# A change to a kernel

A Trainium2 kernel in raw Bass. Each change is traced through the code before it is run; then its result is given, and at the end why.

## The inputs

From the reference program:

~~~python
D_MODEL = 1024
BATCH = 1
SEQ = 512
DEPTH = 2
CHUNK = 64
Q_BLOCK = 128
N_MEM = 256
MAX_STREAM_OFFSET = 4096
LN_EPS = 1e-5
RMS_EPS = 1e-6
DA_HEAD_DIM = 64
DA_V_DIM = 2 * DA_HEAD_DIM
DA_WIDTH = D_MODEL // 2
DA_HEADS = DA_WIDTH // DA_V_DIM
DA_QK = 2 * DA_HEADS * DA_HEAD_DIM
ROPE_THETA = 10000.0
RW_HEAD_DIM = 64
RW_WIDTH = D_MODEL // 4
RW_HEADS = RW_WIDTH // RW_HEAD_DIM
RW_DECAY_RANK = 32
RW_AAA_RANK = 32
RW_GATE_RANK = 64
RW_IN = 3 * RW_WIDTH + RW_DECAY_RANK + RW_AAA_RANK + RW_GATE_RANK
RW_SPLITS = tuple(int(v) for v in np.cumsum([RW_WIDTH, RW_WIDTH, RW_WIDTH, RW_DECAY_RANK, RW_AAA_RANK]))
RW_DECAY_SCALE = math.exp(-0.5)
RW_LNX_EPS = 64e-5
S5_WIDTH = D_MODEL - DA_WIDTH - RW_WIDTH
S5_GROUP_CH = 16
S5_GROUPS = S5_WIDTH // S5_GROUP_CH
S5_STATE = 64
MIX_WIDTH = DA_WIDTH + RW_WIDTH + S5_WIDTH
IN_SIZES = (DA_QK, DA_QK, DA_WIDTH, RW_IN, S5_WIDTH)
IN_WIDTH = sum(IN_SIZES)
IN_SPLITS = tuple(int(v) for v in np.cumsum(IN_SIZES)[:-1])
~~~

The reference program's inputs, by name, type and shape:

~~~text
x: float32 [1, 512, 1024]
mem: float32 [1, 256, 1024]
positions: int32 [1, 512]
w_in: float32 [2, 1024, 2688]
da_lam_q1: float32 [2, 64]
da_lam_k1: float32 [2, 64]
da_lam_q2: float32 [2, 64]
da_lam_k2: float32 [2, 64]
da_subln_g: float32 [2, 128]
rw_mu: float32 [2, 896]
rw_w0: float32 [2, 256]
rw_w2: float32 [2, 32, 256]
rw_a0: float32 [2, 256]
rw_a2: float32 [2, 32, 256]
rw_g2: float32 [2, 64, 256]
rw_k_k: float32 [2, 256]
rw_k_a: float32 [2, 256]
rw_r_k: float32 [2, 4, 64]
rw_lnx_g: float32 [2, 256]
rw_lnx_b: float32 [2, 256]
s5_a_re: float32 [2, 16, 64]
s5_a_im: float32 [2, 16, 64]
s5_b_re: float32 [2, 16, 64, 16]
s5_b_im: float32 [2, 16, 64, 16]
s5_c_re: float32 [2, 16, 16, 64]
s5_c_im: float32 [2, 16, 16, 64]
s5_d: float32 [2, 256]
s5_log_step: float32 [2, 16]
s5_glu_w: float32 [2, 256, 256]
s5_glu_b: float32 [2, 256]
s5_out_g: float32 [2, 256]
w_out: float32 [2, 1024, 1024]
ln1_g: float32 [2, 1024]
ln1_b: float32 [2, 1024]
ca_wq: float32 [2, 1024, 1024]
ca_wkv: float32 [2, 1024, 2048]
ca_wo: float32 [2, 1024, 1024]
ln2_g: float32 [2, 1024]
ln2_b: float32 [2, 1024]
ffn_w_up: float32 [2, 1024, 5632]
ffn_conv_w: float32 [2, 3, 2816]
ffn_conv_b: float32 [2, 2816]
ffn_w_down: float32 [2, 2816, 1024]
ln3_g: float32 [2, 1024]
ln3_b: float32 [2, 1024]
~~~

## The kernel

This version passes the check below. Parts that the changes do not touch are left out, as marked.

~~~python
import math
from contextlib import ExitStack
import numpy as np
import concourse.bass as bass
from concourse import mybir
DEPTH, D, T = 2, 1024, 512
P = 128
KT, NT = D // P, T // P
DA_HEADS, DA_W = 4, 512
RW_W, RW_IN, RW_TILES = 256, 896, 7
S5_W, S5_GROUPS, S5_STATE, S5_CH = 256, 16, 64, 16
S5_TILES = S5_GROUPS * S5_STATE // P
# ... lines 13 to 15 left out
FT = D_FF // P
# ... lines 17 to 42 left out
S1 = {}
S2 = {}
# ... lines 45 to 50 left out
S1_N = _rows(S1, [("ffn_conv_w", 3 * FT), ("ffn_conv_b", FT)])
S2_N = _rows(S2, [("rw_mu", 7), ("rw_w0", 2), ("rw_a0", 2), ("rw_k_k", 2), ("rw_k_a", 2), ("rw_r_k", 2),
# ... lines 53 to 59 left out
def constants():
# ... lines 61 to 86 left out
    lam = np.zeros((DEPTH, 2), np.float32)
    for l in range(DEPTH):
        lam[l] = 0.8 - 0.6 * math.exp(-0.3 * l), 1.0 - (0.8 - 0.6 * math.exp(-0.3 * l))
# ... lines 90 to 93 left out
def build(nc, io):
    f32, f32r, u32, i32 = mybir.dt.float32, mybir.dt.float32r, mybir.dt.uint32, mybir.dt.int32
    ALU, ACT, AX = mybir.AluOpType, mybir.ActivationFunctionType, mybir.AxisListType
    ctx = ExitStack()
    with ctx:
# ... lines 99 to 106 left out
        K = sb("consts", [P, C_W])
        col1, col2, col3 = sb("col1", [P, S1_N]), sb("col2", [P, S2_N]), sb("col3", [P, 24])
        stat = sb("stat", [P, NT, 40])
        lamc = sb("lamc", [P, 4])
        s5c = sb("s5c", [P, 24, S5_TILES])
# ... lines 112 to 128 left out
        PR = view(6144, RW_TILES, T + 2)
        uT = view(9744, 2, T)
        lrw = view(10768, RW_W)
        bn = view(11024, 2, S5_TILES, S5_CH)
        cn = view(11280, 2, 2, P)
# ... lines 134 to 140 left out
        S = WK + 6144
        cT = view(S, 4, P)
# ... lines 143 to 155 left out
        rw = {n: view(R + 512 * i, T) for i, n in enumerate(
# ... lines 157 to 175 left out
        sheet = view(0, 3, P)
        lamr = view(512, 6, 64)
# ... lines 178 to 180 left out
        ident, ones, bones, rot = (K[:, c:c + P] for c in (C_ID, C_ONE, C_BONE, C_ROT))
# ... lines 182 to 187 left out
        S = {}
        def ev(name):
            if name not in S:
                S[name] = sem(name)
            return S[name]
        for i in range(8):
# ... lines 194 to 200 stand in the diff
                     "rw_cum", "rw_decay", "rw_kmod", "rw_rk", "rw_r", "rw_hat", "rw_bonus", "hT_rw", "attn_max", "attn_p", "attn_rs", "hT_da", "rope_done", "ln_var",
                     "ln_hat", "ln_out_dve", "ln_out_pool", "ca_max", "ca_p", "ffn_a", "ffn_c", "ffn_s", "sheets", "lam_in", "lam_exp",
                     "lam_row", "s5_col_v", "s5_col_a"):
            ev(name)
# ... lines 205 to 207 left out
        def raises(name):
            S[name].n += 1
            return S[name].h, 1
        def latest(name):
            return S[name].h, S[name].n
        def bank(g):
            return banks[groups[g][0]]
        def fills(g):
            return S[f"bank{groups[g][0]}_filled"].h, 1
        def filled(g):
            return S[f"bank{groups[g][0]}_filled"].h, groups[g][1] + 1
        def empties(g):
            return S[f"bank{groups[g][0]}_emptied"].h, 1
        def emptied(g):
            return S[f"bank{groups[g][0]}_emptied"].h, groups[g][1] + 1
        def free_for(g):
            return S[f"bank{groups[g][0]}_emptied"].h, groups[g][1]
# ... lines 225 to 274 left out
        def _(pe):
# ... lines 276 to 281 left out
            def take_bank(g, kind="turn"):
                pool = state["pools"][kind]
                b = pool.pop(0)
                pool.append(b)
                assert g not in groups, g
                groups[g] = (b, state["uses"][b])
                state["uses"][b] += 1
                return banks[b]
            mm = nc.tensor.matmul
# ... lines 291 to 370 left out
            def s5_out(j):
                ct, jj = j // 4, j % 4
# ... lines 373 to 490 left out
            def rwkv(j):
# ... lines 492 to 519 left out
                def to_tokens(nm):
                    src = {"A": rw["A"], "v": PR[:, 4 + j, 2:], "Bh": rw["Bh"], "Kh": rw["Kh"]}[nm]
# ... lines 522 to 604 left out
                for par in range(2):
# ... lines 606 to 609 left out
                    for hh in range(2):
# ... lines 611 to 614 left out
                        for i in range(NT):
                            c = slice(256 + i * CH, 256 + (i + 1) * CH)
                            mm(ps[out, c], bT_[rows, i, hc], U(hh, i, rows), start=True, stop=False)
                            ins = mm(ps[out, c], kT_[rows, i, hc], vT_[rows, i, hc], start=False, stop=True)
                    ins.then_inc(*fills(g))
# ... lines 620 to 623 left out
                for c in range(1, NCH - 1):
                    for hh in range(2):
                        r = slice(64 * hh, 64 * hh + 64)
                        g = f"S{j}{c}{hh}"
                        ps = take_bank(g)
                        pe.wait_ge(*free_for(g))
                        mm(ps[r, 0:CH], rG[r, c * CH:(c + 1) * CH], rS[r, c * CH:(c + 1) * CH], start=True, stop=True).then_inc(*fills(g))
# ... lines 631 to 634 left out
                for hh in range(2):
                    r = slice(64 * hh, 64 * hh + 64)
                    g = f"Y{j}{hh}"
                    ps = take_bank(g)
                    pe.wait_ge(*free_for(g))
                    for i in range(NT):
                        c = slice(i * P, (i + 1) * P)
                        mm(ps[r, c], U(hh, i), mRB[:, hh, c], start=i == 0, stop=False, skip_group_check=True)
                        mm(ps[r, c], vT_[:, i, r], mRK[:, hh, c], start=False, stop=False, skip_group_check=True)
                    for c in range(1, NCH):
                        cc = slice(c * CH, (c + 1) * CH)
                        ins = mm(ps[r, cc], rS[r, cc], rQ[r, cc], start=False, stop=c == NCH - 1, skip_group_check=True)
                    ins.then_inc(*fills(g))
                for hh in range(2):
                    pe.wait_ge(*emptied(f"Y{j}{hh}"))
                ps = take_bank(f"ym{j}")
                pe.wait_ge(*free_for(f"ym{j}"))
                mm(ps[:, :], bones, rY, start=True, stop=True).then_inc(*fills(f"ym{j}"))
                pe.wait_ge(S["rw_ysq"].h, j + 1)
                ps = take_bank(f"yv{j}")
                pe.wait_ge(*free_for(f"yv{j}"))
                mm(ps[:, :], bones, rw["t1"], start=True, stop=True).then_inc(*fills(f"yv{j}"))
            def memory_values():
                for h in range(2):
                    out = [take_bank(f"mv{m}{h}", "between") for m in range(MT)]
                    for m in range(MT):
                        pe.wait_ge(*free_for(f"mv{m}{h}"))
                    for half in range(2):
                        c, w = next_chunk()
                        pe.wait_ge(*low_done(c))
                        for m in range(MT):
                            for k in range(4):
                                kk = 4 * half + k
                                ins = product(out[m][:, :], part(memT, ALL, kk, slice(m * P, (m + 1) * P)), part(w, ALL, k), kk == 0, kk == KT - 1)
                                if kk == KT - 1:
                                    ins.then_inc(*fills(f"mv{m}{h}"))
# ... lines 671 to 675 left out
            def cross():
                values = memory_values()
                todo = [(h, i) for h in range(MEM_HEADS) for i in range(NT)]
                def scores(n):
                    h, i = todo[n]
                    g = f"cs{h}{i}"
                    ps = take_bank(g)
                    pe.wait_ge(*free_for(g))
                    for k in range(2):
                        ins = mm(ps[:, 0:N_MEM], q2[:, 2 * h + k, i * P:(i + 1) * P], mK[:, 2 * h + k, :], start=k == 0, stop=k == 1)
                    ins.then_inc(*fills(g))
                def weights(n):
# ... lines 688 to 690 left out
                    if i == NT - 1:
# ... lines 692 to 695 left out
                        for d in range(2):
                            g = f"co{h}{d}"
                            ps = take_bank(g)
                            pe.wait_ge(*free_for(g))
                            for m in range(MT):
                                ins = mm(ps[:, :], mV[:, m, (2 * h + d) * P:(2 * h + d + 1) * P], pT2[:, m, :], start=m == 0, stop=m == 1)
                            ins.then_inc(*fills(g))
# ... lines 703 to 707 left out
                    for _ in range(4 if n < 8 else 0):
                        next(values)
                    weights(n)
            def body(l):
# ... lines 712 to 737 stand in the diff
                pe.wait_ge(*emptied("u0"))
                pe.wait_ge(*emptied("u1"))
# ... lines 740 to 746 stand in the diff
                    if j:
                        s5_out(j - 1)
                    next(steps)
                    if j + 1 < S5_TILES:
                        s5_inputs(j + 1)
                s5_out(S5_TILES - 1)
# ... lines 753 to 771 left out
                for t in range(NT):
                    for h in range(2):
                        g = f"wo{t}{h}"
                        ps = take_bank(g)
                        pe.wait_ge(*free_for(g))
# ... lines 777 to 779 left out
                        ins.then_inc(*fills(g))
# ... lines 781 to 785 left out
                pe.wait_ge(S["mem_loaded"].h, 16)
# ... lines 787 to 821 left out
        small = {}
        @block.sync
        def _(sp):
            def rest():
                sp.wait_ge(quiet.h, 4)
                sp.sem_clear(quiet.h)
                nums = sorted(s.h.num for s in S.values())
                assert nums == list(range(nums[0], nums[-1] + 1))
                sp.sem_clear(range(nums[0], nums[-1] + 1))
                for n in go:
                    sp.sem_inc(go[n].h, 1)
            def load(dst, src):
                sp.dma_start(dst, src).then_inc(S["small_loaded"].h, 16)
                S["small_loaded"].n += 16
            new_segment()
            load(K[:, :], io["const"])
            load(posr.bitcast(i32), io["positions"].to_broadcast([P, T]))
            for h in range(2):
                load(x[:, 2 * h:2 * h + 2, :], io["x"][0, 2 * h * P:(2 * h + 2) * P, :].rearrange("(t p) d -> p t d", p=P))
            rest()
            with sp.Fori(0, DEPTH) as l:
                new_segment()
                def layer_chunk(c):
                    kind = chunks[c]
                    w = io[kind[1]][l]
                    if kind[0] == "chan":
                        return w[:, kind[2]:kind[2] + kind[3]].rearrange("(k p) n -> p k n", p=P)
                    k0, nk, n0, n = kind[2:]
                    return w[k0 * P:(k0 + nk) * P, n0:n0 + n].rearrange("(k p) n -> p k n", p=P)
                def load_chunk(c):
# ... lines 852 to 859 stand in the diff
                        src = src.rearrange("(c a) d -> c (a d)", a=2)
# ... lines 861 to 881 stand in the diff
                    load_chunk(c)
                sp.wait_ge(*low_done(len(chunks) - SLOTS))
                for i, nm in enumerate("gb"):
                    sp.dma_start(lnrow3[:, i, :], io[f"ln3_{nm}"][l].unsqueeze(0).to_broadcast([P, D])).then_inc(S["rows_loaded"].h, 16)
                rest()
            for h in range(2):
                sp.dma_start(io["out"][0, 2 * h * P:(2 * h + 2) * P, :].rearrange("(t p) d -> p t d", p=P),
                             x[:, 2 * h:2 * h + 2, :]).then_inc(out_done.h, 16)
            sp.wait_ge(out_done.h, 32)
        @block.scalar
        def _(act):
            A = nc.scalar.activation
            def prologue():
                act.wait_ge(S["s5_col_v"].h, 1)
                A(ropeS[:, :], tr, ACT.Sin).then_inc(*raises("act_step"))
                act.wait_ge(*latest("act_step"))
                A(tn, tr, ACT.Abs).then_inc(*raises("act_step"))
                act.wait_ge(*latest("act_step"))
                A(ropeC[:, :], tn, ACT.Sin, bias=const("half_pi"), scale=-1.0).then_inc(*raises("act_step"))
                act.wait_ge(*latest("act_step"))
            def body(l):
                def rows(n, dst):
                    for i, nm in enumerate("gb"):
                        act.dma_start(dst[:, i, :], io[f"ln{n}_{nm}"][l].unsqueeze(0).to_broadcast([P, D])).then_inc(S["rows_loaded"].h, 16)
                def chunk_high(c):
                    act.wait_ge(S[f"slot{c % SLOTS}_loaded"].h, 16 * (c // SLOTS + 1))
                    if c >= SLOTS:
                        act.wait_ge(*used[c - SLOTS])
                    A(slot(split[0], c), slot(raw, c), ACT.Copy).then_inc(*raises("chunk_high"))
                    act.wait_ge(*latest("chunk_high"))
                def part_high(name, src, k):
                    A(hT[0][:, k, :], src, ACT.Copy).then_inc(*raises(name))
                    act.wait_ge(*latest(name))
                def copy_out(g, dst, n=T):
                    act.wait_ge(*filled(g))
                    ps = bank(g)
                    A(dst, ps[:, 0:n], ACT.Copy).then_inc(*empties(g))
                    act.wait_ge(*emptied(g))
                def channels_out(tag, t):
                    for h in range(2):
# ... lines 922 to 924 left out
                        A(xT[0][:, 4 * h:4 * h + 4, t * P:(t + 1) * P], ps[:, :].rearrange("p (k t) -> p k t", k=4), ACT.Copy).then_inc(*raises("x_high"))
                        act.wait_ge(*latest("x_high"))
                def layer_norm(n, t):
                    act.wait_ge(S["ln_var"].h, NT * n + t + 1)
                    v = stat[:, t, 1:2]
                    A(v, v, ACT.Ln, bias=const("ln_eps")).then_inc(*raises("act_step"))
                    act.wait_ge(*latest("act_step"))
                    A(v, v, ACT.Exp, scale=-0.5).then_inc(*raises("act_step"))
                    act.wait_ge(*latest("act_step"))
                    shift = stat[:, t, 2:3]
                    A(shift, shift, ACT.Identity, scale=v).then_inc(*raises("act_step"))
                    act.wait_ge(*latest("act_step"))
                    A(x[:, t, :], x[:, t, :], ACT.Identity, bias=shift, scale=v).then_inc(*raises("ln_hat"))
                    act.wait_ge(*latest("ln_hat"))
# ... lines 939 to 948 stand in the diff
                act.wait_ge(S["s5_col_v"].h, 2)
                A(s5c[:, 3, :], s5c[:, 1, :], ACT.Exp).then_inc(*raises("s5_col_a"))
                act.wait_ge(*latest("s5_col_a"))
                A(s5c[:, 8, :], s5c[:, 5, :], ACT.Sin).then_inc(*raises("act_step"))
                act.wait_ge(*latest("act_step"))
                A(s5c[:, 9, :], s5c[:, 5, :], ACT.Abs).then_inc(*raises("act_step"))
# ... lines 955 to 966 stand in the diff
                        act.wait_ge(S["s5_n"].h, 4 * (j - 1))
                    A(s_sin[j % 2], s_turn, ACT.Sin, scale=TWO_PI_SAFE).then_inc(*raises("act_step"))
                    act.wait_ge(*latest("act_step"))
                    A(s_round, s_turn, ACT.Abs).then_inc(*raises("act_step"))
                    act.wait_ge(*latest("act_step"))
                    A(s_cos[j % 2], s_round, ACT.Sin, bias=const("half_pi"), scale=-TWO_PI_SAFE).then_inc(*raises("s5_col_a"))
                    act.wait_ge(*latest("s5_col_a"))
                def s5_inputs_T(j):
# ... lines 975 to 978 left out
                    A(bT, ps[:, 0:2 * P].rearrange("p (a b) -> p a b", a=2), ACT.Copy).then_inc(*empties(f"bT{j}"))
                    act.wait_ge(*emptied(f"bT{j}"))
                copy_out("u0", uT[:, 0, :])
                copy_out("u1", uT[:, 1, :])
                results = [(f"rw{i}", PR[:, i, 2:T + 2]) for i in range(RW_TILES)]
# ... lines 984 to 1000 stand in the diff
                        chunk_high(after[2 * j + 2])
                act.wait_ge(*filled("y1"))
                for ct in range(2):
                    act.wait_ge(*emptied(f"y{ct}"))
                    A(zT[:, ct, :], yT[:, ct, :], ACT.Gelu_apprx_tanh).then_inc(*raises("s5_z"))
                    act.wait_ge(*latest("s5_z"))
                copy_out(*results[-2])
                for n in range(2):
                    act.wait_ge(*filled(f"glu{n}"))
                    ps = bank(f"glu{n}")
                    A(s_r[:, n, :], ps[:, :], ACT.Sigmoid, bias=col2[:, S2["s5_glu_b"][0] + n:S2["s5_glu_b"][0] + n + 1]).then_inc(*empties(f"glu{n}"))
# ... lines 1012 to 1019 left out
                A(yT[:, 0, :], ps[:, :], ACT.Ln, bias=const("rms_eps"), scale=1.0 / S5_W).then_inc(*raises("act_step"))
                act.wait_ge(*latest("act_step"))
                A(yT[:, 1, :], yT[:, 0, :], ACT.Exp, scale=-0.5).then_inc(*empties("s5ss"))
                act.wait_ge(*emptied("s5ss"))
                for ct in range(2):
                    act.wait_ge(S["s5_raw"].h, ct + 1)
                    part_high("hT_high", zT[:, ct, :], 6 + ct)
                act.wait_ge(S["s5_b"].h, S5_TILES)
                act.wait_ge(*filled("glu1"))
                act.dma_start(lev, io["level_masks"]).then_inc(S["levels_loaded"].h, 16)
                for c in range(first["w_out"], first["w_out"] + 2):
                    chunk_high(c)
                act.wait_ge(S["hT_s5"].h, 2)
                def attn_head_out(h):
# ... lines 1034 to 1037 left out
                    A(oh, ps[:, :], ACT.Copy).then_inc(*raises("act_step"))
                    act.wait_ge(*latest("act_step"))
                    A(osq, ps[:, :], ACT.Square).then_inc(*empties(f"o{h}"))
                    act.wait_ge(*emptied(f"o{h}"))
                def attn_head_norm(h):
                    act.wait_ge(*filled(f"oss{h}"))
                    ps = bank(f"oss{h}")
                    A(orr, ps[:, :], ACT.Ln, bias=const("rms_eps"), scale=1.0 / P).then_inc(*empties(f"oss{h}"))
                    act.wait_ge(*emptied(f"oss{h}"))
                    A(orr, orr, ACT.Exp, scale=-0.5).then_inc(*raises("attn_rs"))
# ... lines 1048 to 1051 left out
                def attn_weights_out(n):
# ... lines 1053 to 1058 left out
                    A(aT[:, 0:i + 1, i * P:(i + 1) * P], ps[:, 0:(i + 1) * P].rearrange("p (a b) -> p a b", a=i + 1), ACT.Copy).then_inc(*empties(g))
                    act.wait_ge(*emptied(g))
                for n in range(DA_HEADS * NT + 1):
                    h, i = n // NT, n % NT
                    if n < DA_HEADS * NT:
                        for s in range(2):
# ... lines 1065 to 1070 left out
                            A(AP_[:, 2 * (n % 2) + s, 0:(i + 1) * P], ps[:, 0:(i + 1) * P], ACT.Exp,
                                   bias=stat[:, n % 2, 4 + s:5 + s], scale=0.125, accum_out=stat[:, n % 2, 6 + s:7 + s]).then_inc(*empties(g))
# ... lines 1073 to 1089 left out
                A(LR[32:64, :], PR[32:64, 6, 2:], ACT.Copy).then_inc(*raises("lr_ready"))
# ... lines 1091 to 1208 left out
                for n in range(MEM_HEADS * NT + 1):
# ... lines 1210 to 1223 left out
                    if n in (2, 4, 6, 8):
                        chunk_high(c0 + 5 + n // 2)
                    if n:
# ... lines 1227 to 1232 left out
                        A(pT2[:, :, ii * P:(ii + 1) * P], ps[:, 0:2 * P].rearrange("p (a b) -> p a b", a=2), ACT.Copy).then_inc(*empties(g))
                        act.wait_ge(*emptied(g))
                        if ii == NT - 1:
                            for d in range(2):
                                act.wait_ge(*filled(f"co{hh}{d}"))
                                ps = bank(f"co{hh}{d}")
                                A(o2[0][:, 2 * hh + d, :], ps[:, :], ACT.Copy).then_inc(*raises("o2_high"))
                                act.wait_ge(*latest("o2_high"))
                c0 = first["ffn_up"]
                for c in range(first["ca_wo"] + 2, c0 + 1):
                    chunk_high(c)
# ... lines 1244 to 1249 left out
                chunk_high(c0 + 1)
                act.wait_ge(S["ffn_a"].h, 1)
                def gate_input(i):
# ... lines 1253 to 1256 left out
                    A(fa[:, 2:T + 2], ps[:, :], ACT.Copy).then_inc(*empties(f"fa{i}"))
# ... lines 1258 to 1262 left out
                def hidden_high(i):
                    act.wait_ge(*emptied(f"fg{i}"))
                    A(hid[0][:, i, :], fc[i % 2], ACT.Copy).then_inc(*raises("hid_high"))
                    act.wait_ge(*latest("hid_high"))
                for i in range(0, FT, 2):
# ... lines 1268 to 1270 left out
                    chunk_high(c0 + 2 + i)
# ... lines 1272 to 1274 left out
                    chunk_high(c0 + 3 + i)
                for c in range(first["ffn_down"] + 2, len(chunks)):
                    chunk_high(c)
# ... lines 1278 to 1282 left out
        def _(dve):
            V = nc.vector
            tt, ts, stt = V.tensor_tensor, V.tensor_scalar, V.scalar_tensor_tensor
            mult, add, sub = ALU.mult, ALU.add, ALU.subtract
            def reduce_angle(dst, src, n, last):
                ts(n, src, INV_2PI, ROUND, mult, add).then_inc(*raises("dve_step"))
                dve.wait_ge(*latest("dve_step"))
                ts(n, n, ROUND, None, sub).then_inc(*raises("dve_step"))
                dve.wait_ge(*latest("dve_step"))
                hi, mid, lo = two_pi_parts()
                stt(dst, n, -hi, src, mult, add).then_inc(*raises("dve_step"))
                dve.wait_ge(*latest("dve_step"))
                stt(dst, n, -mid, dst, mult, add).then_inc(*raises("dve_step"))
                dve.wait_ge(*latest("dve_step"))
                stt(dst, n, -lo, dst, mult, add).then_inc(*raises("dve_step"))
                dve.wait_ge(*latest("dve_step"))
                ts(dst, dst, PI_SAFE, -PI_SAFE, ALU.min, ALU.max).then_inc(*raises(last))
                dve.wait_ge(*latest(last))
            def chunk_low(c):
                dve.wait_ge(S["chunk_high"].h, c + 1)
                tt(slot(split[1], c), slot(raw, c), as32(slot(split[0], c)), sub).then_inc(*raises("chunk_low_dve"))
                dve.wait_ge(*latest("chunk_low_dve"))
            def channels_low(tag, t, turn):
                for h in range(2):
# ... lines 1307 to 1310 left out
                    tt(xT[1][at], ps[:, :].rearrange("p (k t) -> p k t", k=4), as32(xT[0][at]), sub).then_inc(*empties(g))
                    dve.wait_ge(*emptied(g))
            def prologue():
                dve.wait_ge(S["small_loaded"].h, 16 * 4)
                V.tensor_copy(posf, posr.bitcast(i32)).then_inc(*raises("dve_step"))
                dve.wait_ge(*latest("dve_step"))
                ts(ang, posf, K[:, C_FREQ:C_FREQ + 1], None, mult).then_inc(*raises("dve_step"))
# ... lines 1318 to 1359 stand in the diff
                dve.wait_ge(*latest("s5_col_v"))
                dve.wait_ge(S["s5_col_a"].h, 1)
                tt(s[1], s[0], are, mult).then_inc(*raises("dve_step"))
                dve.wait_ge(*latest("dve_step"))
# ... lines 1364 to 1368 left out
                ts(s[7], s[6], ROUND13, ROUND13, add, sub).then_inc(*raises("dve_step"))
                dve.wait_ge(*latest("dve_step"))
                tt(s[6], s[6], s[7], sub).then_inc(*raises("dve_step"))
# ... lines 1372 to 1386 left out
                V.reciprocal(s[12], s[12]).then_inc(*raises("dve_step"))
# ... lines 1388 to 1398 left out
                tt(s[15], s[10], aim, mult).then_inc(*raises("dve_step"))
                dve.wait_ge(*latest("dve_step"))
                tt(s[14], s[14], s[15], sub).then_inc(*raises("dve_step"))
# ... lines 1402 to 1408 stand in the diff
                    dve.wait_ge(*emptied(f"rw{i}"))
                    tt(shifted, PR[:, i, 1:T + 1], PR[:, i, 2:T + 2], sub).then_inc(*raises("dve_step"))
                    dve.wait_ge(*latest("dve_step"))
                    stt(PR[:, i, 2:T + 2], shifted, col2[:, i:i + 1], PR[:, i, 2:T + 2], mult, add).then_inc(*raises("shift_done"))
# ... lines 1413 to 1426 left out
                def s5_turns(j):
# ... lines 1428 to 1430 left out
                    ts(m, q, ROUND, ROUND, add, sub).then_inc(*raises("dve_step"))
                    dve.wait_ge(*latest("dve_step"))
                    tt(q, q, m, sub).then_inc(*raises("dve_step"))
# ... lines 1434 to 1436 left out
                    ts(m, q, ROUND, ROUND, add, sub).then_inc(*raises("dve_step"))
                    dve.wait_ge(*latest("dve_step"))
                    tt(q, q, m, sub).then_inc(*raises("s5_tables"))
                    dve.wait_ge(*latest("s5_tables"))
                def s5_padded_b(j):
                    gr, gi = s5c[:, 13, j:j + 1], s5c[:, 14, j:j + 1]
                    br, bi = bn[:, 0, j, :], bn[:, 1, j, :]
# ... lines 1444 to 1447 left out
                    stt(b_parts[:, 2, :], br, gr, b_parts[:, 0, :], mult, sub).then_inc(*raises("dve_step"))
# ... lines 1449 to 1457 left out
                def s5_skip(ct):
                    dve.wait_ge(*filled(f"y{ct}"))
                    ps = bank(f"y{ct}")
# ... lines 1461 to 1470 stand in the diff
                    dve.wait_ge(S["s5_col_a"].h, 4 + j)
                    dve.wait_ge(*filled(f"bu{j}0"))
                    pr = bank(f"bu{j}0")
# ... lines 1474 to 1490 left out
                    for i in range(2):
                        V.tensor_tensor_scan(s_z[i], s5c[:, 3, j:j + 1].to_broadcast([P, T]), s_m[2 * i], 0.0, mult, add).then_inc(*raises("dve_step"))
                        dve.wait_ge(*latest("dve_step"))
                    if j:
                        if j % 4 == 0:
                            dve.wait_ge(*filled(f"y{ct - 1}"))
                        else:
                            dve.wait_ge(S["s5_y"].h, j - ct)
                    tt(s_n[0], s_z[0], cos, mult).then_inc(*raises("s5_n"))
                    dve.wait_ge(*latest("s5_n"))
                    tt(s_n[1], s_z[1], sin, mult).then_inc(*raises("s5_n"))
                    dve.wait_ge(*latest("s5_n"))
                    tt(s_n[2], s_z[0], sin, mult).then_inc(*raises("s5_n"))
# ... lines 1504 to 1514 stand in the diff
                        s5_padded_b(j + 2)
                rotary(7)
                s5_skip(1)
# ... lines 1518 to 1523 left out
                for ct in range(2):
                    g0 = S2["s5_out_g"][0] + ct
                    stt(zT[:, ct, :], zT[:, ct, :], col2[:, g0:g0 + 1], yT[:, 1, :], mult, mult).then_inc(*raises("s5_raw"))
                    dve.wait_ge(*latest("s5_raw"))
                def head_out(h):
                    dve.wait_ge(S["attn_rs"].h, h + 1)
                    stt(oh, oh, lamc[:, 2:3], orr, mult, mult).then_inc(*raises("da_raw"))
                    dve.wait_ge(*latest("da_raw"))
                def attn_maxima(n):
                    h, i = n // NT, n % NT
                    st = stat[:, n % 2, :]
                    for b in range(2):
                        dve.wait_ge(*filled(f"sc{h}{i}{b}"))
                        ps = bank(f"sc{h}{i}{b}")
                        V.reduce_max(st[:, 8 + b:9 + b], ps[:, 0:(i + 1) * P], AX.X).then_inc(*raises("dve_step"))
# ... lines 1539 to 1542 left out
                for n in range(DA_HEADS * NT):
                    h, i = n // NT, n % NT
                    st = stat[:, n % 2, :]
# ... lines 1546 to 1550 left out
                    V.reciprocal(st[:, 6:8], st[:, 6:8]).then_inc(*raises("dve_step"))
                    dve.wait_ge(*latest("dve_step"))
                    tt(st[:, 7:8], st[:, 7:8], lamc[:, 0:1], mult).then_inc(*raises("dve_step"))
# ... lines 1554 to 1562 left out
                for j in range(2):
                    def c2(name):
                        return col2[:, S2[name][0] + j:S2[name][0] + j + 1]
# ... lines 1566 to 1573 left out
                    V.memset(rP[:, :, 0:1], 1.0).then_inc(*raises("dve_step"))
                    dve.wait_ge(*latest("dve_step"))
                    one = const("one").to_broadcast([P, CH])
                    for c in range(NCH):
                        V.tensor_tensor_scan(rP[:, c, 1:], one, t0[:, c * CH:(c + 1) * CH], 0.0, mult, add).then_inc(*raises("rw_cum" if c == NCH - 1 else "dve_step"))
# ... lines 1579 to 1633 left out
                    def masked(nm, hh):
                        dst, mask = {"RBT": (mRB, C_IU), "RKT": (mRK, C_IU), "AKT": (mAK, C_SU)}[nm]
# ... lines 1636 to 1821 left out
                G.tensor_tensor(slot(split[1], c), slot(raw, c), as32(slot(split[0], c)), ALU.subtract).then_inc(*raises("chunk_low_pool"))
# ... lines 1823 to 1880 left out
                        G.tensor_tensor(x[:, t, half], x[:, t, half], gain[:, 0, half], ALU.mult).then_inc(*raises("pool_step"))
# ... lines 1882 to 1902 left out
def kernel(**inputs):
# ... lines 1904 to 1910 left out
    io = {}
    for name, a in arrays.items():
        io[name] = nc.dram_tensor(f"in_{name}", a.shape, _mybir.dt.from_np(a.dtype), kind="ExternalInput").ap()
    io["out"] = nc.dram_tensor("out_0", (1, T, D), _mybir.dt.float32, kind="ExternalOutput").ap()
# ... lines 1915 to 1917 left out
~~~

## The check

Each version is built for the chip and then run in the instruction-level simulator with its race detector on. The run must end, and the outputs must be finite and agree with the reference within bounds. A version can fail by a data race, a semaphore race, a deadlock, NaN or inf, wrong values, a read of memory that it has not written, or a refusal by the build. The simulator fills memory that was never written with NaN and refuses most reads of bytes that still belong to an earlier tile. The race detector takes semaphore waits and drains, with what follows from them, as order. Queue order serves between TensorE's matmuls and transposes, except in the row-tile case below; on another engine it does not order a compute instruction's write after an earlier compute instruction's read, whatever the distance. It also counts as data races, when nothing orders them, two engines on one PSUM bank and 32-partition quadrant, reads included; two matmuls from different row tiles of one tiling mode into one bank and quadrant; and two Pool instructions in which different Q7 cores both read or both write the same 16 partitions, the cores being counted from each operand's start partition. A wait on an engine's compute instruction covers its earlier compute instructions. Most reads of SBUF or PSUM bytes last written under another tensor's name are refused, padding included.

## Change 1, to the kernel above

~~~diff
--- before.py
+++ after.py
@@ -194,7 +194,7 @@
             ev(f"bank{i}_filled"), ev(f"bank{i}_emptied")
         for i in range(SLOTS):
             ev(f"slot{i}_loaded")
-        for name in ("act_step", "dve_step", "pool_step", "chunk_used", "small_loaded", "rows_loaded", "levels_loaded", "mem_loaded", "chunk_high", "chunk_low_pool", "chunk_low_dve",
+        for name in ("act_step", "dve_step", "pool_step", "chunk_used", "small_loaded", "s5_loaded", "s5_b_loaded", "rows_loaded", "levels_loaded", "mem_loaded", "chunk_high", "chunk_low_pool", "chunk_low_dve",
                      "x_high", "mem_high", "o2_high", "hT_high", "s5_raw", "rw_raw", "da_raw", "hid_high", "hid_low",
                      "shift_done", "s5_tables", "s5_b", "s5_c", "s5_w", "s5_n", "s5_x", "s5_y", "s5_z", "s5_g",
                      "s5_sq", "hT_s5", "lr_ready", "rw_kk", "rw_sq", "rw_gram_in", "rw_T", "rw_state", "rw_ysq",
@@ -712,26 +712,16 @@
                 fresh()
                 for t in range(NT):
                     to_channels("x0", t)
-                pe.wait_ge(S["sheets"].h, 1)
-                for i, n in enumerate((S1_N, S2_N, 24)):
+                def sheet_columns(i):
+                    n = (S1_N, S2_N, 24)[i]
                     ps = take_bank(f"sheet{i}")
                     pe.wait_ge(*free_for(f"sheet{i}"))
                     nc.tensor.transpose(ps[:, 0:n], sheet[0:n, i, :], ident[0:n, 0:n]).then_inc(*fills(f"sheet{i}"))
-                ps = take_bank("cT")
-                pe.wait_ge(*free_for("cT"))
-                for i in range(2):
-                    for ct in range(2):
-                        ins = nc.tensor.transpose(ps[:, (2 * i + ct) * P:(2 * i + ct + 1) * P], cn[:, i, ct, :], ident)
-                ins.then_inc(*fills("cT"))
-                pe.wait_ge(S["lam_row"].h, 1)
-                ps = take_bank("lam")
-                pe.wait_ge(*free_for("lam"))
-                mm(ps[:, 0:2], ones[0:1, :], lamr[0:1, 4, 0:2], start=True, stop=True).then_inc(*fills("lam"))
+                pe.wait_ge(S["sheets"].h, 1)
+                sheet_columns(2)
                 for t in range(NT):
                     for h in range(2):
                         pe.wait_ge(*emptied(f"x0{t}{h}"))
-                for nm in ("sheet0", "sheet1", "sheet2", "lam"):
-                    pe.wait_ge(*emptied(nm))
                 share_banks(turn=[0, 1, 2], rot=[3, 7], s5_in=[4, 5], s5_y=[6])
                 project_channels(["u0", "u1"], xT)
                 steps = mixer_projections()
@@ -740,7 +730,24 @@
                 s5_inputs_T(0)
                 next(steps)
                 s5_inputs(0)
+                pe.wait_ge(S["sheets"].h, 2)
+                sheet_columns(0)
+                sheet_columns(1)
+                ps = take_bank("cT")
+                pe.wait_ge(*free_for("cT"))
+                for i in range(2):
+                    for ct in range(2):
+                        ins = nc.tensor.transpose(ps[:, (2 * i + ct) * P:(2 * i + ct + 1) * P], cn[:, i, ct, :], ident)
+                ins.then_inc(*fills("cT"))
                 for j in range(S5_TILES):
+                    if j == 1:
+                        pe.wait_ge(S["lam_row"].h, 1)
+                        ps = take_bank("lam")
+                        pe.wait_ge(*free_for("lam"))
+                        mm(ps[:, 0:2], ones[0:1, :], lamr[0:1, 4, 0:2], start=True, stop=True).then_inc(*fills("lam"))
+                    if j == 2:
+                        for nm in ("sheet0", "sheet1", "sheet2", "lam"):
+                            pe.wait_ge(*emptied(nm))
                     next(steps)
                     if j + 1 < S5_TILES:
                         s5_inputs_T(j + 1)
@@ -852,8 +859,15 @@
                     if c >= SLOTS:
                         sp.wait_ge(*low_done(c - SLOTS))
                     sp.dma_start(slot(raw, c), layer_chunk(c)).then_inc(S[f"slot{c % SLOTS}_loaded"].h, 16)
-                load(sheet[0:S1["ffn_conv_w"][1], 0, :], io["ffn_conv_w"][l].rearrange("j (c p) -> (j c) p", p=P))
-                load(sheet[S1["ffn_conv_b"][0]:S1_N, 0, :], io["ffn_conv_b"][l].rearrange("(c p) -> c p", p=P))
+                early = [(sheet[8:16, 2, :], io["s5_a_re"][l].rearrange("(j a) p -> j (a p)", a=2)),
+                         (sheet[16:24, 2, :], io["s5_a_im"][l].rearrange("(j a) p -> j (a p)", a=2)),
+                         (lamr[0:8, 5, 0:2], io["s5_log_step"][l].rearrange("(j a) -> j a", a=2))]
+                early += [(bn[:, i, :, :], io[f"s5_b_{nm}"][l].rearrange("(j a) p h -> (a p) j h", a=2)) for i, nm in enumerate(("re", "im"))]
+                for i, (dst, src) in enumerate(early):
+                    sp.dma_start(dst, src).then_inc(S["s5_loaded" if i < 3 else "s5_b_loaded"].h, 16)
+                    if i == 2:
+                        load_chunk(0)
+                load_chunk(1)
                 for name, (at, n) in S2.items():
                     src = io[name][l]
                     if name == "rw_r_k":
@@ -861,21 +875,17 @@
                     else:
                         src = src.rearrange("(c p) -> c p", p=P)
                     load(sheet[at:at + n, 1, :], src)
-                load(sheet[8:16, 2, :], io["s5_a_re"][l].rearrange("(j a) p -> j (a p)", a=2))
-                load(sheet[16:24, 2, :], io["s5_a_im"][l].rearrange("(j a) p -> j (a p)", a=2))
-                load(lamr[0:8, 5, 0:2], io["s5_log_step"][l].rearrange("(j a) -> j a", a=2))
+                for i, nm in enumerate(("re", "im")):
+                    for dup in range(2):
+                        load(cn[:, i, :, dup * 64:dup * 64 + 64], io[f"s5_c_{nm}"][l].rearrange("(c g) h p -> (g h) c p", c=2))
+                load(sheet[0:S1["ffn_conv_w"][1], 0, :], io["ffn_conv_w"][l].rearrange("j (c p) -> (j c) p", p=P))
+                load(sheet[S1["ffn_conv_b"][0]:S1_N, 0, :], io["ffn_conv_b"][l].rearrange("(c p) -> c p", p=P))
                 for i, name in enumerate(("da_lam_q1", "da_lam_k1", "da_lam_q2", "da_lam_k2")):
                     load(lamr[0:1, i, :], io[name][l].unsqueeze(0))
                 load(lamr[0:1, 4, 2:4], io["lambda_inits"][l].unsqueeze(0))
-                load_chunk(0)
-                load_chunk(1)
                 load(lrw[0:32, :], io["rw_w2"][l])
                 load(lrw[32:64, :], io["rw_a2"][l])
                 load(lrw[64:128, :], io["rw_g2"][l])
-                for i, nm in enumerate(("re", "im")):
-                    load(bn[:, i, :, :], io[f"s5_b_{nm}"][l].rearrange("(j a) p h -> (a p) j h", a=2))
-                    for dup in range(2):
-                        load(cn[:, i, :, dup * 64:dup * 64 + 64], io[f"s5_c_{nm}"][l].rearrange("(c g) h p -> (g h) c p", c=2))
                 load(gluw, io["s5_glu_w"][l].rearrange("(k p) n -> p k n", p=P))
                 small["layer"] = S["small_loaded"].n
                 for c in range(2, len(chunks)):
@@ -939,10 +949,6 @@
                 for t in range(NT):
                     channels_out("x0", t)
                 chunk_high(0)
-                chunk_high(1)
-                act.wait_ge(S["lam_in"].h, 1)
-                A(lamr[0:1, 4, 4:6], lamr[0:1, 4, 6:8], ACT.Exp).then_inc(*raises("lam_exp"))
-                act.wait_ge(*latest("lam_exp"))
                 act.wait_ge(S["s5_col_v"].h, 1)
                 A(s5c[:, 0, :], col3[:, 0:8], ACT.Exp).then_inc(*raises("s5_col_a"))
                 act.wait_ge(*latest("s5_col_a"))
@@ -955,12 +961,6 @@
                 act.wait_ge(*latest("act_step"))
                 A(s5c[:, 9, :], s5c[:, 9, :], ACT.Sin, bias=const("half_pi"), scale=-1.0).then_inc(*raises("s5_col_a"))
                 act.wait_ge(*latest("s5_col_a"))
-                act.wait_ge(*filled("cT"))
-                ps = bank("cT")
-                A(cT[:, 0:2, :], ps[:, 0:2 * P].rearrange("p (a b) -> p a b", a=2), ACT.Copy).then_inc(*raises("act_step"))
-                act.wait_ge(*latest("act_step"))
-                A(cT[:, 2:4, :], ps[:, 2 * P:].rearrange("p (a b) -> p a b", a=2), ACT.Copy, scale=-1.0).then_inc(*empties("cT"))
-                act.wait_ge(*emptied("cT"))
                 def s5_tables(j):
                     act.wait_ge(S["s5_tables"].h, j + 1)
                     if j >= 2:
@@ -984,17 +984,28 @@
                 results += [(f"q{i}", qT[:, i, :]) for i in range(4)] + [(f"k{i}", kT[:, i, :]) for i in range(4)]
                 results += [(f"v{t}", vtok[:, t, :]) for t in range(NT)]
                 after = {1: 3, 3: 4, 5: 5, 6: 6, 8: 7, 10: 8, 12: 9, 14: 10}
+                s5_tables(0)
+                chunk_high(1)
                 chunk_high(2)
-                s5_tables(0)
                 s5_inputs_T(0)
+                s5_tables(1)
                 copy_out(*results[0])
+                act.wait_ge(S["lam_in"].h, 1)
+                A(lamr[0:1, 4, 4:6], lamr[0:1, 4, 6:8], ACT.Exp).then_inc(*raises("lam_exp"))
+                act.wait_ge(*latest("lam_exp"))
+                act.wait_ge(*filled("cT"))
+                ps = bank("cT")
+                A(cT[:, 0:2, :], ps[:, 0:2 * P].rearrange("p (a b) -> p a b", a=2), ACT.Copy).then_inc(*raises("act_step"))
+                act.wait_ge(*latest("act_step"))
+                A(cT[:, 2:4, :], ps[:, 2 * P:].rearrange("p (a b) -> p a b", a=2), ACT.Copy, scale=-1.0).then_inc(*empties("cT"))
+                act.wait_ge(*emptied("cT"))
                 for j in range(S5_TILES):
                     copy_out(*results[2 * j + 1])
                     if j + 1 < S5_TILES:
                         s5_inputs_T(j + 1)
                     if 2 * j + 1 in after:
                         chunk_high(after[2 * j + 1])
-                    if j + 1 < S5_TILES:
+                    if 1 < j + 1 < S5_TILES:
                         s5_tables(j + 1)
                     copy_out(*results[2 * j + 2])
                     if 2 * j + 2 in after:
@@ -1318,42 +1329,15 @@
                 dve.wait_ge(*latest("dve_step"))
                 reduce_angle(tr, ang, tn, "s5_col_v")
             def body(l):
-                dve.wait_ge(S["small_loaded"].h, small["layer"])
+                dve.wait_ge(S["s5_loaded"].h, 48)
                 V.tensor_copy(sheet[0:8, 2, :].rearrange("p (a b) -> p a b", a=2), lamr[0:8, 5, 0:2].unsqueeze(2).to_broadcast([8, 2, 64])).then_inc(*raises("sheets"))
                 dve.wait_ge(*latest("sheets"))
-                for i in range(2):
-                    tt(lamr[0:1, 2 * i, :], lamr[0:1, 2 * i, :], lamr[0:1, 2 * i + 1, :], mult).then_inc(*raises("dve_step"))
-                    dve.wait_ge(*latest("dve_step"))
-                    V.reduce_sum(lamr[0:1, 4, 6 + i:7 + i], lamr[0:1, 2 * i, :], AX.X).then_inc(*raises("lam_in" if i else "dve_step"))
-                    dve.wait_ge(*latest("lam_in" if i else "dve_step"))
                 for t in range(NT):
                     channels_low("x0", t, 0)
-                dve.wait_ge(S["lam_exp"].h, 1)
-                tt(lamr[0:1, 4, 0:1], lamr[0:1, 4, 5:6], lamr[0:1, 4, 4:5], sub).then_inc(*raises("dve_step"))
-                dve.wait_ge(*latest("dve_step"))
-                tt(lamr[0:1, 4, 0:1], lamr[0:1, 4, 0:1], lamr[0:1, 4, 2:3], sub).then_inc(*raises("dve_step"))
-                dve.wait_ge(*latest("dve_step"))
-                V.tensor_copy(lamr[0:1, 4, 1:2], lamr[0:1, 4, 3:4]).then_inc(*raises("lam_row"))
-                dve.wait_ge(*latest("lam_row"))
-                dve.wait_ge(*filled("sheet0"))
-                ps = bank("sheet0")
-                V.tensor_copy(col1[:, :], ps[:, 0:S1_N]).then_inc(*empties("sheet0"))
-                dve.wait_ge(*emptied("sheet0"))
-                dve.wait_ge(*filled("sheet1"))
-                ps = bank("sheet1")
-                V.tensor_copy(col2[:, :], ps[:, 0:S2_N]).then_inc(*empties("sheet1"))
-                dve.wait_ge(*emptied("sheet1"))
                 dve.wait_ge(*filled("sheet2"))
                 ps = bank("sheet2")
                 V.tensor_copy(col3[:, :], ps[:, 0:24]).then_inc(*empties("sheet2"))
                 dve.wait_ge(*emptied("sheet2"))
-                dve.wait_ge(*filled("lam"))
-                ps = bank("lam")
-                V.tensor_copy(lamc[:, 0:2], ps[:, 0:2]).then_inc(*empties("lam"))
-                dve.wait_ge(*emptied("lam"))
-                g0 = S2["da_subln_g"][0]
-                tt(lamc[:, 2:3], col2[:, g0:g0 + 1], lamc[:, 1:2], mult).then_inc(*raises("dve_step"))
-                dve.wait_ge(*latest("dve_step"))
                 s = [s5c[:, i, :] for i in range(24)]
                 are, aim = col3[:, 8:16], col3[:, 16:24]
                 V.memset(stat[:, 0, 38:39], 0.0).then_inc(*raises("s5_col_v"))
@@ -1402,7 +1386,6 @@
                 dve.wait_ge(*latest("dve_step"))
                 tt(s[14], s[14], s[12], mult).then_inc(*raises("dve_step"))
                 dve.wait_ge(*latest("dve_step"))
-                dve.wait_ge(*emptied("cT"))
                 V.memset(PR[:, :, 0:2], 0.0).then_inc(*raises("dve_step"))
                 dve.wait_ge(*latest("dve_step"))
                 def token_shift(i):
@@ -1461,10 +1444,34 @@
                     stt(yT[:, ct, :], uT[:, ct, :], col2[:, S2["s5_d"][0] + ct:S2["s5_d"][0] + ct + 1], ps[:, :], mult, add).then_inc(*empties(f"y{ct}"))
                     dve.wait_ge(*emptied(f"y{ct}"))
                 s5_turns(0)
+                dve.wait_ge(S["s5_b_loaded"].h, 32)
                 s5_padded_b(0)
                 dve.wait_ge(S["s5_col_a"].h, 4)
                 s5_turns(1)
                 s5_padded_b(1)
+                dve.wait_ge(S["small_loaded"].h, small["layer"])
+                V.memset(stat[:, 0, 38:39], 0.0).then_inc(*raises("sheets"))
+                dve.wait_ge(*latest("sheets"))
+                for i in range(2):
+                    tt(lamr[0:1, 2 * i, :], lamr[0:1, 2 * i, :], lamr[0:1, 2 * i + 1, :], mult).then_inc(*raises("dve_step"))
+                    dve.wait_ge(*latest("dve_step"))
+                    V.reduce_sum(lamr[0:1, 4, 6 + i:7 + i], lamr[0:1, 2 * i, :], AX.X).then_inc(*raises("lam_in" if i else "dve_step"))
+                    dve.wait_ge(*latest("lam_in" if i else "dve_step"))
+                dve.wait_ge(S["lam_exp"].h, 1)
+                tt(lamr[0:1, 4, 0:1], lamr[0:1, 4, 5:6], lamr[0:1, 4, 4:5], sub).then_inc(*raises("dve_step"))
+                dve.wait_ge(*latest("dve_step"))
+                tt(lamr[0:1, 4, 0:1], lamr[0:1, 4, 0:1], lamr[0:1, 4, 2:3], sub).then_inc(*raises("dve_step"))
+                dve.wait_ge(*latest("dve_step"))
+                V.tensor_copy(lamr[0:1, 4, 1:2], lamr[0:1, 4, 3:4]).then_inc(*raises("lam_row"))
+                dve.wait_ge(*latest("lam_row"))
+                dve.wait_ge(*filled("sheet0"))
+                ps = bank("sheet0")
+                V.tensor_copy(col1[:, :], ps[:, 0:S1_N]).then_inc(*empties("sheet0"))
+                dve.wait_ge(*emptied("sheet0"))
+                dve.wait_ge(*filled("sheet1"))
+                ps = bank("sheet1")
+                V.tensor_copy(col2[:, :], ps[:, 0:S2_N]).then_inc(*empties("sheet1"))
+                dve.wait_ge(*emptied("sheet1"))
                 for j in range(S5_TILES):
                     ct = j // 4
                     cos, sin = s_cos[j % 2], s_sin[j % 2]
@@ -1504,11 +1511,21 @@
                     dve.wait_ge(*latest("s5_n"))
                     tt(s_n[3], s_z[1], cos, mult).then_inc(*raises("s5_n"))
                     dve.wait_ge(*latest("s5_n"))
+                    if j == 0:
+                        dve.wait_ge(*emptied("cT"))
                     for i in range(2):
                         tt(cpad[:, i, :], cT[:, 2 * i + ct, :], s5_mask(j), mult).then_inc(*raises("s5_c" if i else "dve_step"))
                         dve.wait_ge(*latest("s5_c" if i else "dve_step"))
                     if j == 4:
                         s5_skip(0)
+                    if j == 1:
+                        dve.wait_ge(*filled("lam"))
+                        ps = bank("lam")
+                        V.tensor_copy(lamc[:, 0:2], ps[:, 0:2]).then_inc(*empties("lam"))
+                        dve.wait_ge(*emptied("lam"))
+                        g0 = S2["da_subln_g"][0]
+                        tt(lamc[:, 2:3], col2[:, g0:g0 + 1], lamc[:, 1:2], mult).then_inc(*raises("dve_step"))
+                        dve.wait_ge(*latest("dve_step"))
                     if j + 2 < S5_TILES:
                         dve.wait_ge(S["s5_col_a"].h, 5 + j)
                         s5_turns(j + 2)
~~~

### Trace

1. Hunks in order.
 - Names: semaphores `s5_loaded`, `s5_b_loaded` are added.
 - PE start: only `sheet_columns(2)` remains before `share_banks`. The waits on emptied `sheet0..2` and `lam` leave that place.
 - PE after `s5_inputs(0)`: `sheets`>=2, `sheet0`, `sheet1` and `cT`. The `lam` matmul goes to j=1 and the four emptied waits to j=2.
 - Sync: three DMAs on `s5_loaded`, two on `s5_b_loaded`, chunk 0 between them, chunk 1 next, then the other loads.
 - ACT: `chunk_high(1)`, the `lam_exp` step and the `cT` copies move later; `s5_tables(1)` moves earlier.
 - DVE: first wait becomes `s5_loaded`>=48. The lambda sums, `col1` and `col2` follow `s5_padded_b(1)`; `lamc` goes to j=1; the `cT` wait goes to j=0.

2. Can the new DMA semaphores pass early? `early` has 3+2 entries. Indices 0..2 give 3*16=48 and indices 3..4 give 2*16=32. DVE waits 48 and 32, the full totals. The Trainium skill's DMA page says that only the full count means all data landed; these are full counts with no later DMA on either name. `ev` puts both in `S`, and `rest()` clears the whole range of `S` each segment, so layer 2 starts from zero. Closed.

3. Who writes what `sheet_columns(2)` reads? It reads `sheet[0:24, 2, :]`. Rows 8:16 and 16:24 come from DMAs 0 and 1. Rows 0:8 come from DVE's `V.tensor_copy(sheet[0:8, 2, :]...` out of `lamr[0:8, 5, 0:2]`, DMA 2. DVE waits 48 before the copy, and that copy raises `sheets` to 1. PE waits 1. Closed.

4. Who covers `sheet0`, `sheet1` and `cn`? Their DMAs count in `small_loaded`. DVE now waits `small["layer"]`, then a memset of `stat[:, 0, 38:39]` raises `sheets` to 2; PE waits 2 before all three groups. `small["layer"]` is taken from `.n` after the last `load`, so dropping five loads changes the total consistently. `lrw` and `gluw` are in the same total, so later PE readers are covered too. The memset rewrites a byte range DVE wrote earlier, with `latest("s5_col_v")` waited in between. Closed.

5. Is `bn` covered? `s5_padded_b(0)` reads `bn[:, 0, 0, :]`, and `s5_b_loaded`>=32 stands directly before it. Closed.

6. Does moving `chunk_high(1)` starve PE? ACT reaches it only after `copy_out("u0")`, `copy_out("u1")` and `s5_tables(0)`. If `u1` needed chunk 1, this would hang. The chunk list is left out. The `after` table gives the spacing: chunk 3 follows result 1, chunk 4 result 3, chunk 5 result 5, then chunk 6 follows result 6 (the odd seventh `rw` tile). That fits two tiles per chunk, with chunk 0 being `u0`,`u1` and chunk 1 being `rw0`,`rw1`. Then `rw0` is the first user of chunk 1, and `chunk_high(1)` precedes `copy_out(*results[0])`. The order 0,1,2 of the `chunk_high` count is kept. `s5_tables(0)` needs `s5_turns(0)`, which DVE reaches after `col3` and the column algebra, with no printed wait for chunk 1. Closed on the printed lines.

7. Cycle around the moved lambda work? DVE before `sheets`=2 needs `s5_col_a`>=4. The three column raises give 3, `s5_tables(0)` gives 4. ACT then does chunks 1 and 2, `s5_inputs_T(0)` (needs PE's bT0, hence `s5_padded_b(0)`, which precedes), `s5_tables(1)` (needs `s5_turns(1)`, which follows count 4), `rw0`, then `lam_in`. DVE raises `lam_in` after `sheets`=2 with no ACT wait between. ACT raises `lam_exp`, and DVE goes on to `sheet0`. PE meanwhile has issued `rw0`, `s5_inputs(0)` (bT0 already emptied by ACT) and passes `sheets`>=2. No cycle.

8. Banks in `turn=[0,1,2]`. `sheet0`, `sheet1`, `cT` are consecutive takes, so they are distinct banks. Each needs the group three takes earlier emptied: at the latest `rw0`, which ACT empties before it waits `cT`. `rw1` then needs `sheet0` emptied by DVE, which needs only `lam_exp`, before which ACT waits for no `rw1`. `sheet2` is no longer awaited before `share_banks`, but each printed take waits `free_for`, keyed to the bank's use count. The free waits inside `project_channels` are left out.

9. `lam` at j=1 and the wait at j=2. PE at j=1 needs `lam_row`, raised before DVE's loop. DVE empties `lam` in its j=1 trip, after `filled("bu10")` (PE's j=0 `s5_inputs(1)`), `s5_col_a`>=5 (`s5_tables(1)`) and `s5_y`>=1 from `s5_out(0)`, which PE issues in j=1. If the bT groups also rotate through `turn` (left out), the next use of lam's bank is at worst the second `next(steps)` of j=1, which stands after `s5_out(0)`. So PE does not block before giving DVE what it needs. `s5_inputs_T(2)` at j=1 needs `s5_padded_b(2)`, done at the end of DVE's j=0. Lines 1474-1490 are hidden; the rest closes.

10. Do the longer-lived `sheet` (0..384) and `lamr` (512..896) meet another view? `PR` begins at 6144 and qT, kT and vtok together need 3*2048=6144 columns, so qT may well lie at 0. PE step counting: `rw0` before the loop, `rw1`,`rw2` at j=0, `rw3`,`rw4` at j=1, `rw5`,`rw6` at j=2, `q0` at j=3. PE waits emptied `sheet0`, `sheet1`, `sheet2` and `lam` at the head of j=2. ACT writes `qT` only after `filled("q0")`, hence after those reads. DVE's own lamr reads precede `lam_row`; ACT's lamr write is awaited through `lam_exp`. Even under that layout the accesses are ordered. `cn`, at 11280..11792, meets no printed view.

11. Later `col2`, `cT`, `lamc` readers. `token_shift` and `s5_skip` are called after the sheet1 copy in the printed lines. `cpad` at j=0 reads `cT` behind `emptied("cT")`, and j=1..7 follow on DVE. `lamc[:, 2:3]` needs `col2` (copied, waited) and the copied `lamc[:, 1:2]` (waited through `emptied("lam")`). The first `lamc` use is in the attention loop. `PR[:, :, 0:2]` memset, now without the cT wait, touches columns 0:2 while ACT writes 2:; disjoint. Closed.

12. ACT order of `s5_tables(0)` and `(1)`. They share `s_turn` and `s_round`. DVE runs `s5_turns(1)` only after `s5_col_a`>=4, raised at the end of table 0, and `s5_turns(2)` after 5. The loop guard `1 < j + 1` starts with table 2, so none runs twice. `s5_n` is awaited for j>=2 only, when the halves are reused. Closed.

13. Semaphore races: `emptied("sheet0")` at j=2 is awaited when its bank has moved on, but the wait is a lower value already ordered through `free_for`. Increments on a bank alternate strictly through PE. Closed.

14. Forecast: no fault appears in the printed lines. The riskiest new access is PE's late read of `sheet` and `lamr` against a `qT` write, closed by `filled("q0")`, for which ACT waits before that write. What remains is hidden chunk, Pool and bank code, where a hang or a race would be the likeliest trouble. The version is expected to pass.

Verdict before the run: it passes the check (chance of passing: 80 in 100).

### Result

The version passed the check.

## Why change 1 passed

A near version failed with a semaphore race:

~~~text
SemaphoreRace: DVE (I-6965) waits for semaphore $129 s5_loaded >= 48, which can be met by SP (I-4858) (incremented it to 16), SP (I-4859) (incremented it to 32), SP (I-4864) (incremented it to 48) and also by SP (I-4864) (incremented it to 48), SP (I-4876) (incremented it to 64), SP (I-4877) (incremented it to 80): on hardware the wait may pass after either.
~~~

From that version to this one:

~~~diff
--- before.py
+++ after.py
@@ -195,5 +195,5 @@
         for i in range(SLOTS):
             ev(f"slot{i}_loaded")
-        for name in ("act_step", "dve_step", "pool_step", "chunk_used", "small_loaded", "s5_loaded", "rows_loaded", "levels_loaded", "mem_loaded", "chunk_high", "chunk_low_pool", "chunk_low_dve",
+        for name in ("act_step", "dve_step", "pool_step", "chunk_used", "small_loaded", "s5_loaded", "s5_b_loaded", "rows_loaded", "levels_loaded", "mem_loaded", "chunk_high", "chunk_low_pool", "chunk_low_dve",
                      "x_high", "mem_high", "o2_high", "hT_high", "s5_raw", "rw_raw", "da_raw", "hid_high", "hid_low",
                      "shift_done", "s5_tables", "s5_b", "s5_c", "s5_w", "s5_n", "s5_x", "s5_y", "s5_z", "s5_g",
@@ -865,5 +865,5 @@
                 early += [(bn[:, i, :, :], io[f"s5_b_{nm}"][l].rearrange("(j a) p h -> (a p) j h", a=2)) for i, nm in enumerate(("re", "im"))]
                 for i, (dst, src) in enumerate(early):
-                    sp.dma_start(dst, src).then_inc(S["s5_loaded"].h, 16)
+                    sp.dma_start(dst, src).then_inc(S["s5_loaded" if i < 3 else "s5_b_loaded"].h, 16)
                     if i == 2:
                         load_chunk(0)
@@ -1445,5 +1445,5 @@
                     dve.wait_ge(*emptied(f"y{ct}"))
                 s5_turns(0)
-                dve.wait_ge(S["s5_loaded"].h, 80)
+                dve.wait_ge(S["s5_b_loaded"].h, 32)
                 s5_padded_b(0)
                 dve.wait_ge(S["s5_col_a"].h, 4)
~~~

The easiest place to break is the new early load. Five DMAs feed two different waits. DVE first needs the three that fill `sheet[8:16, 2, :]`, `sheet[16:24, 2, :]` and `lamr[0:8, 5, 0:2]`; the two `bn` loads come later.

The line that keeps it right is `S["s5_loaded" if i < 3 else "s5_b_loaded"].h, 16`: `s5_loaded` ends at 3*16=48 and `s5_b_loaded` at 2*16=32. `dve.wait_ge(S["s5_loaded"].h, 48)` and `dve.wait_ge(S["s5_b_loaded"].h, 32)` are therefore full totals.

In the near version all five raised `s5_loaded`, with waits of 48 and 80. Its message says the wait for 48 can be met by I-4858, I-4859 and I-4864, and also by I-4864, I-4876 and I-4877: the last two are therefore most likely the `bn` loads, though the message names only SP. DVE could then have copied the step sizes, and released PE's transpose, before the first loads landed.

The deciding rule comes from the message and from the Trainium skill's DMA page: DMAs in flight that share a semaphore can fill an intermediate count, which does not tell which data landed.

The late reads of `sheet` and `cn` hold through the `small["layer"]` wait and the second raise of `sheets`, and PE's late read of `lamr` through its wait on `lam_row`.

On a chip. No chip run of this version is shown, and a pass in the simulator leaves that open.

The trace in hindsight. The forecast was right. Step 2 decided it: full totals "with no later DMA on either name", which is exactly what the near version lacked.

Step 11 is false in one place: "`token_shift` and `s5_skip` are called after the sheet1 copy in the printed lines". Only `s5_skip` has printed calls; `token_shift` is printed as a definition without a call, so its order against the `col2` copy rested on left-out lines.

Step 6 guessed the chunk list from `after`; steps 8 and 9 rested on unseen takes and on left-out lines, and step 10 on an assumed place for `qT`. The pass shows no hang and no race there in the simulator, but does not show the layout itself.

To carry over. When loads are split so that a consumer can start on the first few, check that each wait asks for the whole total of its semaphore, or that every later DMA that raises the same one is ordered after the wait or after the increments that the wait counts.
